# A change to a kernel

A Trainium2 kernel in Tile. Each change is traced through the code before it is run; then its result is given, and at the end why.

## The inputs

From the reference program:

~~~python
D_MODEL = 1024
BATCH = 1
SEQ = 512
DEPTH = 1
D_MIX = D_MODEL
D_S5 = D_MIX // 2
S5_GROUP = 16
N_S5_GROUPS = D_S5 // S5_GROUP
S5_STATE = 64
D_GDN = D_MIX - D_S5
GDN_HEAD_DIM = 128
N_GDN_HEADS = D_GDN // GDN_HEAD_DIM
CONV_WIDTH = 4
CHUNK = 64
D_IN = D_S5 + 4 * D_GDN + 2 * N_GDN_HEADS
N_EXPERT_GROUPS = 4
EXPERTS_PER_GROUP = 8
N_EXPERTS = N_EXPERT_GROUPS * EXPERTS_PER_GROUP
TOP_K_IN_GROUP = 2
D_EXPERT = D_MODEL // 4
N_MOD = 6
EPS = 1e-6
DEPTH_2 = 2
N_META = 16
BLOCK = 128
PAD = BLOCK - N_META
D_RNN = D_MODEL
LRU_BLOCKS = 8
LRU_BS = D_RNN // LRU_BLOCKS
LRU_C = 8.0
CONV_A = 4
N_Q_HEADS = 16
N_KV_HEADS = 2
HEAD_DIM = 64
Q_PER_KV = N_Q_HEADS // N_KV_HEADS
WINDOW = 128
Q_DIM = N_Q_HEADS * HEAD_DIM
KV_DIM = N_KV_HEADS * HEAD_DIM
EVEN_IN = 2 * D_RNN + Q_DIM + 2 * KV_DIM
EVEN_MIX = D_RNN + Q_DIM
D_SSM = 2 * D_MODEL
SSD_HEADDIM = 64
SSD_HEADS = D_SSM // SSD_HEADDIM
SSD_GROUPS = 8
SSD_HPG = SSD_HEADS // SSD_GROUPS
SSD_STATE = 128
CONV_C = 4
def setup_inputs(seed=0):
    out = dict(first_inputs(seed))
    for name, value in second_inputs(seed + 1).items():
        if name != "x":
            out[name + "_2"] = value
    return out
def setup_inputs(seed=0):
    import zlib
    import numpy as np
    out = dict(_drawn_inputs(seed))
    spreads = {}
    factors = {'norm1_g': 3.403,
     'lam_re': 64.0,
     'log_step': 101.464,
     's5_b_re': 158.568,
     's5_b_im': 150.832,
     's5_c_re': 167.456,
     's5_c_im': 157.536,
     'w_glu': 2.837,
     'b_glu': 64.0,
     'gdn_norm_g': 3.889,
     'l0_lru_b_a_2': 33.578,
     'l0_lru_b_x_2': 8.0,
     'l0_ffn_conv_b_2': 5.375,
     'l1_ssm_conv_b_2': 7.726,
     'l1_ffn_conv_b_2': 8.0,
     'norm2_g': 6.214,
     'lam_im': 35.304}
    for name, (base, spread) in spreads.items():
        noise = np.random.default_rng([zlib.crc32(name.encode()), seed]).standard_normal(out[name].shape)
        drawn = base * np.exp(spread * noise) if base else spread * noise
        out[name] = jnp.asarray(drawn.astype(out[name].dtype))
    for name, factor in factors.items():
        out[name] = (out[name] * factor).astype(out[name].dtype)
    return out
~~~

## The kernel

This version passes the check below. Parts that the changes do not touch are left out, as marked.

~~~python
from contextlib import ExitStack, contextmanager
import concourse.bass as bass
import concourse.tile as tile
from concourse import mybir
F32 = mybir.dt.float32
F32R = mybir.dt.float32r
BF16 = mybir.dt.bfloat16
I32 = mybir.dt.int32
U32 = mybir.dt.uint32
AF = mybir.ActivationFunctionType
ALU = mybir.AluOpType
AX = mybir.AxisListType
PSUM = bass.MemoryType.PSUM
DRAM = bass.MemoryType.DRAM
EPS = 1e-6
# ... lines 16 to 22 left out
class Stream:
    def __init__(self, kb, ra=4, sa=2):
        self.kb, self.ra, self.sa = kb, ra, sa
# ... lines 26 to 29 left out
    def plan(self, name, ap, split=True, width=128):
        self.units.append((name, ap, split, width))
# ... lines 32 to 41 left out
    def _split(self):
        i = self.ns
        name, ap, split, width = self.units[i]
        t, n = self.raw.pop(i)
# ... lines 46 to 56 left out
    def ensure(self, i):
        last = len(self.units) - 1
        while self.nd <= min(i + self.ra, last):
            self._load()
        if self.stop is not None:
            last = min(last, self.stop - 1)
        while self.ns <= min(i + self.sa, last):
            self._split()
    def take(self, name):
# ... lines 66 to 69 left out
        return self.parts.pop(i)
class PE:
    def __init__(self, tc):
        self.tc, self.fixed, self.last = tc, False, None
    def _add(self, ins):
        if self.fixed:
            if self.last is not None:
# ... lines 77 to 81 left out
    def fix(self, on):
        self.fixed, self.last = on, None
    def matmul(self, *a, **k):
        return self._add(self.tc.nc.tensor.matmul(*a, **k))
    def transpose(self, *a, **k):
        return self._add(self.tc.nc.tensor.transpose(*a, **k))
class KB:
# ... lines 89 to 113 left out
    def later(self, n):
        self.tc.cur_priority += n
        yield
        self.tc.cur_priority -= n
    def name(self, s):
        self.uid += 1
        return f"{s}_{self.uid}"
    def ps(self, tag="acc"):
        return self.pp.tile([128, self.nb, 512], F32, tag=tag, bufs=self.nps[tag], name=self.name("ps"))
    def aux(self):
        return self.ps("aux")
    def bank(self, tag):
        return self.pp.tile([128, 512], F32, tag=tag, bufs=self.nps[tag], name=self.name("pb"))
    def sb(self, shape, dt, tag, bufs):
        return self.sp.tile(shape, dt, tag=tag, bufs=bufs, name=self.name(tag))
    def phase(self, name):
        return self.tc.tile_pool(name=name, bufs=1, reuse_waits="tile")
    def x8(self, dt=F32):
        return self.sb([128, 8, T2], dt, "x8", 4)[:, :, :self.T]
    def row(self, pool, tag, bufs, dt=F32):
        return pool.tile([128, self.T], dt, tag=tag, bufs=bufs, name=self.name(tag))
    def consts(self, vecs, cst):
# ... lines 136 to 140 left out
        self.ident = self.C("ident")
# ... lines 142 to 155 left out
    def mm_step(self, ps, w, xh, xl, j, k, first, last):
# ... lines 157 to 159 left out
        for i, (t0, n) in enumerate(self.H):
            mm(ps[:m, i, :n], wh, xh(k)[:, t0:t0 + n], start=first, stop=False)
        for i, (t0, n) in enumerate(self.H):
            mm(ps[:m, i, :n], wh, xl(k)[:, t0:t0 + n], start=False, stop=False)
        for i, (t0, n) in enumerate(self.H):
            mm(ps[:m, i, :n], wl, xh(k)[:, t0:t0 + n], start=False, stop=last)
    def gemm(self, xh, xl, jobs, group=2, fine=False):
        i = 0
        while i < len(jobs):
            g = jobs[i:i + group]
            i += len(g)
            group_now = len(g)
            group = 1
            if group_now > 1:
                ws = [self.S.take(u[0][0]) for u, _ in g]
                pss = [self.ps() for _ in g]
                n = g[0][0][0][1]
                for k in range(n):
                    for w, ps in zip(ws, pss):
                        self.mm_step(ps, w, xh, xl, k, k, k == 0, k == n - 1)
                        if fine:
                            yield False
                for (u, evac), ps in zip(g, pss):
                    evac(ps)
                    yield True
            else:
                units, evac = g[0]
                ps = self.ps()
                tot = sum(n for _, n in units)
                k = 0
                for nm, n in units:
                    w = self.S.take(nm)
                    for j in range(n):
                        self.mm_step(ps, w, xh, xl, j, k, k == 0, k == tot - 1)
                        if fine:
                            yield False
                        k += 1
                evac(ps)
                yield True
    def square_into(self, acc, src, first, eng=None):
        nc = self.nc
        if first:
            nc.scalar.activation(acc, src, AF.Square)
            return
        t = self.sb([128, self.T], F32, "sq", 2)
        if len(acc.shape) == 3:
            t = self.hv(t)
# ... lines 207 to 212 stand in the diff
        if T % 128:
            starts.append(T - 128)
        m = len(starts)
        ps = self.aux()
        for c, s in enumerate(starts):
# ... lines 218 to 225 stand in the diff
        t = self.sb([128, 32], F32, "r1", 2)[:, :m]
        r = self.sb([128, 32], F32, "r2", 2)[:, :m]
        nc.gpsimd.tensor_tensor(r0, ms, self.C("mhalf")[:, :m], op=ALU.pow)
        nc.vector.tensor_tensor(t, r0, r0, op=ALU.mult)
        nc.vector.tensor_tensor(t, t, ms, op=ALU.mult)
        nc.vector.tensor_scalar(t, t, -0.5, 1.5, op0=ALU.mult, op1=ALU.add)
        nc.vector.tensor_tensor(r, r0, t, op=ALU.mult)
        return r
    def bcast(self, r, starts):
        nc = self.nc
        ps = self.aux()
        done = 0
        for c, s in enumerate(starts):
            e = s + 128
            while done < e:
                hi = done // self.H[0][1]
                off = done - hi * self.H[0][1]
                n = min(e - done, self.H[0][1] - off)
                self.pe.matmul(ps[:, hi, off:off + n], r[:, c:c + 1].to_broadcast([128, 128]),
                                 self.ident[:, done - s:done - s + n], start=True, stop=True)
                done += n
        return ps
    def residual(self, y, rps, h, gpre):
        nc = self.nc
        xh, xl = self.x8(F32R), self.x8(F32R)
        acc = self.sb([128, self.T], F32, "acc", 2)
# ... lines 252 to 262 left out
    def rstd_sb(self, acc, n):
        rp = self.rstd(acc, n)
        r = self.sb([128, self.T], F32, "rstd", 1)
        self.nc.scalar.activation(self.hv(r), self.pv(rp), AF.Copy)
# ... lines 267 to 281 left out
def ffn(kb, pool, lay, xh, xl, acc, state):
# ... lines 283 to 287 left out
    def conv_in(q, ps):
        x = kb.row(pool, "fx", 2)
        nc.vector.tensor_tensor(kb.hv(x), kb.pv(ps), kb.hv(box["r"]), op=ALU.mult)
        a = kb.row(pool, "fa", 3)
# ... lines 292 to 297 left out
        def f(ps):
            if "r" not in box:
                box["r"] = kb.rstd_sb(acc, D)
            a = conv_in(c, ps)
            nc.scalar.activation(a, a, AF.Gelu_apprx_tanh)
            gcur[c] = a
        return f
    def evac_u(c):
        def f(ps):
            a = conv_in(22 + c, ps)
            g = gcur.pop(c)
            nc.vector.tensor_tensor(a, a, g, op=ALU.mult)
            ah[c] = kb.row(pool, "ah", 12, F32R)
            al[c] = kb.row(pool, "al", 12, F32R)
            nc.scalar.activation(ah[c], a, AF.Copy)
            nc.vector.tensor_tensor(al[c], a, f32(ah[c]), op=ALU.subtract)
        return f
    def upjobs(cs):
        for c in cs:
            yield [(f"{lay}u{c}", 8)], evac_g(c)
            yield [(f"{lay}u{22 + c}", 8)], evac_u(c)
    yacc = kb.sb([128, T], F32, "acc", 2)
    kb.psum(3, 1)
    def evac_d(hf, m):
        def f(ps):
            y = box["y"]
            if hf == 0:
                nc.scalar.activation(kb.hv(y[:, m]), kb.pv(ps), AF.Copy)
                return
            nc.vector.tensor_tensor(kb.hv(y[:, m]), kb.pv(ps), kb.hv(y[:, m]), op=ALU.add)
            kb.square_into(yacc, y[:, m], m == 0)
            nc.scalar.activation(y[:, m], y[:, m], AF.Copy, scale=kb.V(f"{lay}_ffn_post_norm", m))
        return f
    X = (lambda k: xh[:, k], lambda k: xl[:, k])
    yield from kb.gemm(*X, list(upjobs(range(12))), group=2)
    y = box["y"] = kb.x8()
    state["y"] = lambda k: y[:, k]
    for hf in range(2):
        base = hf * 11
        jobs = [([(f"{lay}d{hf}{m}a", 6), (f"{lay}d{hf}{m}b", 5)], evac_d(hf, m)) for m in range(8)]
        yield from kb.gemm(lambda k: ah[base + k], lambda k: al[base + k], jobs, group=1)
        if hf == 0:
            yield from kb.gemm(*X, list(upjobs(range(12, 22))), group=1)
# ... lines 341 to 355 left out
    ts, tt, stt = kb.nc.vector.tensor_scalar, kb.nc.vector.tensor_tensor, kb.nc.vector.scalar_tensor_tensor
# ... lines 357 to 364 left out
        tt(out, out, r, op=ALU.mult)
# ... lines 366 to 369 left out
    tt(out, out, i.bitcast(F32), op=ALU.mult)
    ts(n, x, -87.3, None, op0=ALU.is_ge)
    tt(out, out, n, op=ALU.mult)
GELU_C = 0.7978845608028654
def gelu2(kb, out, x, t):
    nc = kb.nc
    nc.scalar.activation(t, x, AF.Square)
# ... lines 377 to 380 left out
def softplus(kb, out, x, t1, t2, t3):
    nc = kb.nc
    nc.scalar.activation(t1, x, AF.Abs)
    nc.scalar.activation(t1, t1, AF.Exp, scale=-1.0)
# ... lines 385 to 401 left out
def l0_mixer(kb, pool, xh, xl, acc, state):
# ... lines 403 to 405 left out
    X = (lambda k: xh[:, k], lambda k: xl[:, k])
    def lru(dt=F32):
        return kb.row(pool, "lru", 14, dt)
# ... lines 409 to 411 left out
    def load_wax(h):
        for w, n in enumerate(("l0_lru_w_a", "l0_lru_w_x")):
# ... lines 414 to 434 left out
    def evac_xr(j):
        def f(ps):
            if j % 4 == 0:
                load_wax(j // 4)
            x = kb.row(pool, "tx", 2)
            scaled(ps, x)
            c = kb.row(pool, "tc", 2)
            cw = lambda t: kb.V("l0_lru_conv_w", t * 8 + j)
            nc.scalar.activation(c, x, AF.Identity, bias=kb.V("l0_lru_conv_b", j), scale=cw(3))
            for s in (1, 2, 3):
                nc.vector.scalar_tensor_tensor(c[:, s:], x[:, :-s], cw(3 - s), c[:, s:], op0=ALU.mult, op1=ALU.add)
            if j % 2 == 0:
                R2[j // 2] = pt([128, 2, T], "S", 3)
            r = R2[j // 2][:, j % 2]
            mn = kb.row(pool, "tm", 1)
            U[j] = lru()
            for w, b in ((0, "l0_lru_b_a"), (1, "l0_lru_b_x")):
                for t0, n in kb.H:
                    p = kb.bank("g")[:, :n]
                    t = slice(t0, t0 + n)
                    nc.tensor.matmul(p, wax[w][:, 128 * (j % 4):128 * (j % 4) + 128], c[:, t], start=True, stop=True)
                    if w == 0:
                        nc.scalar.activation(mn[:, t], p, AF.Relu, bias=nb[:, j:j + 1], scale=-1.0)
                        nc.scalar.activation(r[:, t], p, AF.Abs, bias=kb.V(b, j))
                    else:
                        nc.scalar.activation(U[j][:, t], p, AF.Tanh, bias=hb[:, j:j + 1], scale=0.5)
            nc.scalar.activation(r, r, AF.Tanh, scale=0.5)
            nc.scalar.activation(mn, mn, AF.Exp, scale=-1.0)
            nc.vector.scalar_tensor_tensor(r, r, 1.0, mn, op0=ALU.add, op1=ALU.mult)
            nc.vector.scalar_tensor_tensor(U[j], U[j], 1.0, c, op0=ALU.add, op1=ALU.mult)
        return f
    def recurrence(js):
        A = {}
        R = R2[js[0] // 2]
        for j in js:
            A[j] = lru()
            r = R[:, j % 2]
            nc.scalar.activation(A[j], r, AF.Exp, scale=cneg(j))
            nc.scalar.activation(r, r, AF.Tanh, scale=cpos(j))
            q = kb.row(pool, "tm", 1)
            nc.scalar.activation(q, A[j], AF.Square)
# ... lines 476 to 480 left out
    khl = [pt([128, T], "khl", 2, F32R) for _ in range(2)]
# ... lines 482 to 487 left out
    def evac_k(ps):
        x = kb.row(pool, "tx", 2)
        scaled(ps, x)
        hilo(khl[0], khl[1], x)
    def evac_v(ps):
        scaled(ps, vf)
        p = kb.bank("g")
        nc.tensor.transpose(p[:16, :128], vf[:, 0:16], kb.ident)
        nc.scalar.activation(vmeta, p[:16, :128], AF.Copy)
    def evac_q(j):
        def f(ps):
            x = kb.row(pool, "tx", 2)
            scaled(ps, x)
            hilo(qh[:, j], ql[:, j], x)
        return f
    def heads3(dst, j, kv, t0, n, kk, N):
        r = slice(kv * 64, kv * 64 + 64)
        for i, (q, k) in enumerate(((qh, 0), (qh, 1), (ql, 0))):
# ... lines 506 to 509 left out
    def attention_meta():
        P = pt([128, 2, 16], "mP", 1)
        ps = [kb.bank("t") for _ in range(2)]
# ... lines 513 to 524 left out
        nc.vector.tensor_reduce(st[:, 0], P, axis=AX.X, op=ALU.max)
        nc.vector.tensor_tensor(st[:, 0], st[:, 0], s8, op=ALU.max)
        nc.vector.tensor_scalar(st[:, 1], st[:, 0], -0.125, None, op0=ALU.mult)
        for kv in range(2):
            nc.scalar.activation(P[:, kv], P[:, kv], AF.Exp, bias=st[:, 1, kv:kv + 1], scale=0.125,
                                 accum_out=st[:, 2, kv:kv + 1])
        nc.vector.tensor_tensor(s8, s8, st[:, 0], op=ALU.subtract)
        nc.scalar.activation(s8, s8, AF.Exp, scale=0.125)
# ... lines 533 to 535 left out
        ps = kb.bank("t").rearrange("p (a b) -> p a b", a=2)
        for kv in range(2):
            nc.vector.tensor_scalar(P[:, kv], P[:, kv], st[:, 3, kv:kv + 1], None, op0=ALU.mult)
            nc.tensor.transpose(ps[:16, kv, :128], P[:, kv], kb.ident)
# ... lines 540 to 547 left out
    def attention_block(i):
# ... lines 549 to 552 left out
        if lo > NMETA:
            kk = [pt([128, 256], "kcat", 2, F32R) for _ in range(2)]
# ... lines 555 to 563 left out
        ps = kb.bank("t")
        vh, vl = pt([128, 2, 128], "vh", 2, F32R), pt([128, 2, 128], "vl", 2, F32R)
        for c in ch:
            nc.tensor.transpose(ps[:kc[c], 128 * c:128 * c + 128], vv[:, 128 * c:128 * c + kc[c]], kb.ident)
# ... lines 568 to 571 left out
    def softmax(blk, kv, j0):
        t0, n, nk, kk, kc, ch, vh, vl, dist = blk
        S = pt([128, 4, 248], "S", 3)
# ... lines 575 to 584 left out
        nc.vector.tensor_reduce(m, S[:n, :, :nk], axis=AX.X, op=ALU.max)
# ... lines 586 to 588 left out
        for q in range(4):
            nc.scalar.activation(S[:n, q, :nk], S[:n, q, :nk], AF.Exp, bias=negm[:, q:q + 1], scale=0.125,
                                 accum_out=sm_[:, q:q + 1])
        nc.scalar.activation(es, es, AF.Exp, scale=0.125)
# ... lines 593 to 597 left out
    def values(blk, kv, j0, S):
        t0, n, nk, kk, kc, ch, vh, vl, dist = blk
        ph, pl = {}, {}
        for c in ch:
            ph[c], pl[c] = pt([128, 416], "ph", 3, F32R), pt([128, 416], "pl", 3, F32R)
            ps = kb.bank("t")
            for q in range(4):
                nc.tensor.transpose(ps[:kc[c], n * q:n * q + n], S[:n, q, 128 * c:128 * c + kc[c]], kb.ident[:n, :n])
# ... lines 606 to 608 left out
        for x, (v, p, c) in enumerate(terms):
# ... lines 610 to 614 left out
    def attention():
        todo = None
        for i in range(len(QB)):
            blk = attention_block(i)
            for kv in range(2):
                for j0 in (0, 4):
                    S = softmax(blk, kv, j0)
                    if todo:
                        values(*todo)
                    todo = (blk, kv, j0, S)
                    yield
        values(*todo)
        yield
    def evac_gate(j):
        def f(ps):
            x, q = kb.row(pool, "tx", 2), kb.row(pool, "tc", 2)
            scaled(ps, x)
            gelu2(kb, x, x, q)
            nc.vector.scalar_tensor_tensor(U[j], x, 0.5, U[j], op0=ALU.mult, op1=ALU.mult)
        return f
    kb.psum(2, 1, g=2)
    for j, _ in enumerate(kb.gemm(*X, [([(f"xr{j}", 8)], evac_xr(j)) for j in range(8)], group=2)):
        if j % 2 == 1:
            recurrence(range(j - 1, j + 1))
        yield
    yield from kb.gemm(*X, [([("k", 8)], evac_k), ([("v", 8)], evac_v)] +
                       [([(f"q{j}", 8)], evac_q(j)) for j in range(8)], group=1)
    kb.psum(2, 0, s=2, t=2)
    attention_meta()
    yacc = kb.sb([128, T], F32, "acc", 2)
    y = {}
    def evac_oa(m):
        def f(ps):
            y[m] = lru()
            nc.scalar.activation(kb.hv(y[m]), kb.pv(ps), AF.Copy)
        return f
    def evac_ob(m):
        def f(ps):
            nc.vector.tensor_tensor(kb.hv(y[m]), kb.pv(ps), kb.hv(y[m]), op=ALU.add)
            kb.square_into(yacc, y[m], m == 0)
            nc.scalar.activation(y[m], y[m], AF.Copy, scale=kb.V("l0_mix_post_norm", m))
        return f
    def rest():
        yield from kb.gemm(*X, [([(f"ga{j}", 8)], evac_gate(j)) for j in range(8)], group=1)
# ... lines 659 to 661 left out
        yield from kb.gemm(lambda k: yah[:, k], lambda k: yal[:, k],
                           [([(f"l0o0{m}", 8)], evac_oa(m)) for m in range(8)], group=1)
    fg = rest()
    for x, _ in enumerate(attention()):
        if x % 5 != 4:
            next(fg, None)
        yield
    yield from fg
    kb.psum(3, 1)
    yield from kb.gemm(lambda k: qh[:, k], lambda k: ql[:, k], [([(f"l0o1{m}", 8)], evac_ob(m)) for m in range(8)],
                       group=1)
# ... lines 673 to 688 left out
def l1_mixer(kb, pool, dram, xh, xl, acc, state):
    nc = kb.nc
    kb.psum(2, 1, s=2)
# ... lines 692 to 695 left out
    def row():
        return kb.row(pool, "row", 12)
    def scaled(ps, dst, m=128):
# ... lines 699 to 709 left out
    def evac_dt(ps):
        r = [row()[:32] for _ in range(6)]
# ... lines 712 to 716 left out
        nc.scalar.activation(na, kb.V("l1_a_log")[:32], AF.Exp)
        nc.vector.tensor_scalar(t1, sp, na, -1.0, op0=ALU.mult, op1=ALU.mult)
        for t0, n in CK:
            nc.vector.tensor_tensor_scan(cs[:, t0:t0 + n], kb.C("ones1")[:32].to_broadcast([32, n]), t1[:, t0:t0 + n],
                                         0.0, op0=ALU.mult, op1=ALU.add)
            nc.scalar.activation(t2[:, t0:t0 + n], cs[:, t0:t0 + n], AF.Exp, bias=cs[:, t0 + n - 1:t0 + n], scale=-1.0)
        nc.scalar.dma_start(cs_d, cs)
        nc.vector.tensor_tensor(t2, t2, sp, op=ALU.mult)
        nc.scalar.activation(t3, cs, AF.Exp)
# ... lines 726 to 728 left out
        for a, src in enumerate((sp, t2, cs)):
            for c, (t0, n) in enumerate(CK):
                nc.tensor.transpose(p4[:n, a, c], src[:, t0:t0 + n], kb.ident[:32, :32])
# ... lines 732 to 735 left out
    def evac_conv(key, q):
        def f(ps):
            x = kb.row(pool, "tx", 2)
            scaled(ps, x)
            c = row()
            cw = lambda t: kb.V("l1_ssm_conv_w", t * 32 + q)
            nc.scalar.activation(c, x, AF.Identity, bias=kb.V("l1_ssm_conv_b", q), scale=cw(3))
            for s in (1, 2, 3):
                nc.vector.scalar_tensor_tensor(c[:, s:], x[:, :-s], cw(3 - s), c[:, s:], op0=ALU.mult, op1=ALU.add)
            nc.scalar.activation(c, c, AF.Silu)
            R[key] = c
        return f
    def evac_z(q):
        def f(ps):
            c = row()
            scaled(ps, c)
            nc.scalar.activation(c, c, AF.Silu)
            R["z", q] = c
        return f
    def jobs():
        yield [("dt", 8)], evac_dt
        for g in range(8):
            yield [(f"B{g}", 8)], evac_conv(("B", g), 16 + g)
            yield [(f"C{g}", 8)], evac_conv(("C", g), 24 + g)
            for i in range(2):
                yield [(f"x{2 * g + i}", 8)], evac_conv(("x", 2 * g + i), 2 * g + i)
            for i in range(2):
                yield [(f"z{2 * g + i}", 8)], evac_z(2 * g + i)
    P = {}
    def prep(g):
        cd = pt([128, 4, 3], "cd", 2)
        P["cd", g] = cd
        for i in range(2):
# ... lines 769 to 776 left out
            for c, (t0, n) in enumerate(CK):
# ... lines 778 to 780 left out
            nc.scalar.activation(d[:, :, :L0], d[:, :, :L0], AF.Exp)
            nc.scalar.activation(d[:L1, :, L0:], d[:L1, :, L0:], AF.Exp)
            nc.scalar.activation(cd[:, 2 * i:2 * i + 2], bc[:, :, 227:428:100], AF.Exp)
            P["d", g, i] = d
    yh, yl = {}, {}
    Y = [kb.x8() for _ in range(2)]
    def ssd(g):
        B, C = R.pop(("B", g)), R.pop(("C", g))
        xs = [R.pop(("x", 2 * g + i)) for i in range(2)]
        ps = kb.bank("s").rearrange("p (c n) -> p c n", c=4)
        Bt = pt([128, 4, 128], "Bt", 1)
        for c in range(4):
            t0, n = CK[c]
            nc.tensor.transpose(ps[:n, c], B[:, t0:t0 + n], kb.ident)
        nc.scalar.activation(Bt[:, 0], ps[:, 0], AF.Copy)
        nc.scalar.activation(Bt[:L1, 1:], ps[:L1, 1:], AF.Copy)
        ps = kb.aux().rearrange("p a b -> p (a b)")[:, 84:84 + T]
# ... lines 798 to 808 left out
        for i in range(2):
            nc.tensor.transpose(p0[:, 128 * i:128 * i + 128], xs[i][:, :L0], kb.ident)
# ... lines 811 to 815 left out
        for i in range(2):
            p1 = kb.bank("s").rearrange("p (c n) -> p c n", c=4)
            for c in range(1, 5):
                t0, n = CK[c]
                nc.tensor.transpose(p1[:n, c - 1], xs[i][:, t0:t0 + n], kb.ident)
# ... lines 821 to 828 left out
        cd = P.pop(("cd", g))
        for c2 in range(2):
            ps = kb.bank("s")
            for c in (2 * c2, 2 * c2 + 1):
# ... lines 833 to 835 left out
                if c == 0:
                    nc.scalar.activation(pv[:, 0], st, AF.Copy)
                    continue
# ... lines 839 to 841 left out
        gacc = kb.sb([128, T], F32, "acc", 2)
        ys = []
        for i in range(2):
            d = P.pop(("d", g, i))
# ... lines 846 to 850 left out
            for c, (t0, n) in enumerate(CK):
# ... lines 852 to 859 left out
            t, e = kb.row(pool, "ty", 2), P.pop(("e", g, i))
            y = Y[g // 4][:, q % 8]
            ys.append(y)
# ... lines 863 to 865 left out
            nc.vector.tensor_tensor(y, y, R.pop(("z", q)), op=ALU.mult)
            kb.square_into(gacc, y, i == 0)
        rps = kb.rstd(gacc, 256)
        for y in ys:
            nc.vector.tensor_tensor(kb.hv(y), kb.hv(y), kb.pv(rps), op=ALU.mult)
    X = (lambda k: xh[:, k], lambda k: xl[:, k])
    for j, _ in enumerate(kb.gemm(*X, list(jobs()), group=2)):
# ... lines 873 to 876 left out
        yield
    yacc = kb.sb([128, T], F32, "acc", 2)
# ... lines 879 to 886 left out
    def evac_o(u, m):
        def f(ps):
            if u == 0:
                y[m] = row()
                nc.scalar.activation(kb.hv(y[m]), kb.pv(ps), AF.Copy)
                return
            nc.vector.tensor_tensor(kb.hv(y[m]), kb.pv(ps), kb.hv(y[m]), op=ALU.add)
            kb.square_into(yacc, y[m], m == 0)
            nc.scalar.activation(y[m], y[m], AF.Copy, scale=kb.V("l1_mix_post_norm", m))
        return f
    for u in range(2):
# ... lines 898 to 906 left out
        yield from kb.gemm(hi, lo, [([(f"l1o{u}{m}", 8)], evac_o(u, m)) for m in range(8)], group=1)
# ... lines 908 to 913 left out
class Ada:
    def __init__(self, kb, cs, mod):
        self.kb, self.cs, self.mod = kb, cs, mod
        self.ps = None
    def step(self, b, k):
        kb, nc = self.kb, self.kb.nc
        if k == 0:
            self.ps = kb.bank("ada")
        w = [kb.S.take(f"ada{b}{k}{hf}")[0] for hf in range(2)]
        for r in range(4):
            kb.pe.matmul(self.ps[32 * r:32 * r + 1], self.cs[:, k:k + 1],
                             w[r // 2][:, 512 * (r % 2):512 * (r % 2) + 512], start=k == 0, stop=k == 7)
        if k == 7:
            self.finish(b)
    def finish(self, b):
        kb, nc, ps = self.kb, self.kb.nc, self.ps
        rows = kb.sb([128, 512], F32, "acc", 2)
# ... lines 931 to 938 left out
        for i in range(4):
            kb.pe.transpose(pt[:, 128 * i:128 * i + 128], rows[:, 128 * i:128 * i + 128], kb.ident)
# ... lines 941 to 949 left out
class S5:
    def __init__(self, kb, pool, dram, big, tab):
        self.kb, self.pool, self.dram, self.nc = kb, pool, dram, kb.nc
# ... lines 953 to 959 left out
        tt = self.nc.vector.tensor_tensor
        tt(t[0], a[0], b[0], op=ALU.mult)
        tt(t[1], a[1], b[1], op=ALU.mult)
        tt(o[0], t[0], t[1], op=ALU.subtract)
        tt(t[0], a[0], b[1], op=ALU.mult)
        tt(t[1], a[1], b[0], op=ALU.mult)
        tt(o[1], t[0], t[1], op=ALU.add)
    def params(self):
        kb, nc, pt = self.kb, self.nc, self.pt
# ... lines 969 to 976 left out
        tt, ts, stt = nc.vector.tensor_tensor, nc.vector.tensor_scalar, nc.vector.scalar_tensor_tensor
        ei = pt([128, 32], "s5i", 1, I32)
        exp_small(kb, st, ls, t0, t1, ei)
        tt(ar, lr, st, op=ALU.mult)
        tt(ai, li, st, op=ALU.mult)
        exp_small(kb, mag, ar, t0, t1, ei)
        tt(rho, mag, mag, op=ALU.mult)
        tt(rho, rho, rho, op=ALU.mult)
        tt(rho, rho, rho, op=ALU.mult)
# ... lines 986 to 996 left out
        tt(t0, t0, t0, op=ALU.mult)
# ... lines 998 to 1009 left out
        tt(t0, lr, lr, op=ALU.mult)
        tt(t1, li, li, op=ALU.mult)
        tt(t0, t0, t1, op=ALU.add)
# ... lines 1013 to 1039 left out
        while k < 64:
# ... lines 1041 to 1061 left out
        tt(self.Dm, v[:, :, None].to_broadcast([16, 32, 16]),
           kb.ident[:16, None, :16].to_broadcast([16, 32, 16]), op=ALU.mult)
    def matrices(self, e):
        kb, nc, pt = self.kb, self.nc, self.pt
# ... lines 1066 to 1068 left out
        tt = nc.vector.tensor_tensor
# ... lines 1070 to 1080 left out
        ps = kb.bank("s").rearrange("p (g m) -> p g m", g=4)
        for i in range(4):
            nc.tensor.transpose(ps[:, i], BT[:, i].rearrange("p s h -> p (s h)"), kb.ident)
        B = pt([128, 4, 128], "s5B", 1)
        nc.scalar.activation(B, ps, AF.Copy)
        ps = kb.bank("s").rearrange("p (g m) -> p g m", g=4)
# ... lines 1087 to 1108 left out
        kb, nc, pt = self.kb, self.nc, self.pt
        B, G, T = M
        g = slice(4 * e, 4 * e + 4)
        tt = nc.vector.tensor_tensor
# ... lines 1113 to 1115 left out
        ps = kb.bank("s")
# ... lines 1117 to 1120 left out
        ps = kb.bank("s")
        nc.tensor.matmul(ps[:, :256], perm, V, start=True, stop=True)
        tt(v4(W), v4(ps[:, :256]), s, op=ALU.mult)
        tt(v4(V), v4(V), c, op=ALU.mult)
        tt(V, V, W, op=ALU.add)
# ... lines 1126 to 1129 left out
        ps = kb.bank("s")
# ... lines 1131 to 1134 left out
        tt(v4(V), v4(V), c, op=ALU.mult)
# ... lines 1136 to 1138 left out
        kb, nc, pt = self.kb, self.nc, self.pt
        B, G, T = M
        ps = kb.bank("s")
# ... lines 1142 to 1148 left out
    def row(self, q, r):
        nc, pt, kb = self.nc, self.pt, self.kb
        for e in (2 * q, 2 * q + 1):
            M = self.matrices(e)
            re = r[:, 4 * (e % 2):4 * (e % 2) + 4]
            self.outputs(q, e, re, self.states(e, re, M), M)
        y = self.Y[:, q].rearrange("p (t b) -> p t b", t=8)
        nc.scalar.dma_start(y, self.yd[q].rearrange("t h g b -> (h g) t b"))
        flat = self.Y[:, q]
        gelu2(kb, flat, flat, pt([128, 512], "s5g", 1))
        return flat
    def glu(self, ys):
        kb, nc, pt = self.kb, self.nc, self.pt
        z = kb.x8(F32R)
        zh, zl = ([z[:, 4 * i + q] for q in range(4)] for i in range(2))
        for q, y in enumerate(ys):
            nc.vector.tensor_scalar(y, y, 0.5, None, op0=ALU.mult)
            nc.scalar.activation(zh[q], y, AF.Copy)
            nc.vector.tensor_tensor(zl[q], y, f32(zh[q]), op=ALU.subtract)
        def evac(m):
            def f(ps):
                t = pt([128, 512], "s5g", 1)
                nc.scalar.activation(t, ps[:, 0], AF.Sigmoid, bias=kb.V("b_glu", m))
                nc.vector.tensor_tensor(t, ys[m], t, op=ALU.mult)
# ... lines 1173 to 1179 stand in the diff
        self.R = {}
    def pt(self, shape, tag, bufs, dt=F32):
        return self.pool.tile(shape, dt, tag=tag, bufs=bufs, name=self.kb.name(tag))
    def gates(self, ps):
        kb, nc, pt = self.kb, self.nc, self.pt
        tt = nc.vector.tensor_tensor
        ab = pt([128, 512], "gE", 1)[:36]
        nc.scalar.activation(ab, ps[:36, 0], AF.Copy)
        p = kb.bank("g")[:, :144].rearrange("p (c x) -> p c x", c=4)
        for c in range(4):
            kb.pe.transpose(p[:, c], ab[:, 128 * c:128 * c + 128], kb.ident[:36, :36])
        self.col = pt([128, 5, 4, 4], "gcol", 1)
        t = pt([128, 5, 4, 4], "gtmp", 1)
        x, sp, t1, t2, t3 = (t[:, i] for i in range(5))
        hb = lambda n: kb.V(n, 0, 4)[:, None].to_broadcast([128, 4, 4])
        tt(x, p[:, :, :4], hb("dt_bias"), op=ALU.add)
        nc.scalar.activation(t3, p[:, :, 32:36], AF.Tanh, scale=0.5)
        nc.vector.tensor_scalar(self.col[:, 1], t3, 0.5, 0.5, op0=ALU.mult, op1=ALU.add)
        softplus(kb, sp, x, t1, t2, t3)
        nc.scalar.activation(t1, hb("a_log"), AF.Exp)
        nc.vector.scalar_tensor_tensor(x, sp, -1.0, t1, op0=ALU.mult, op1=ALU.mult)
        p = kb.bank("g")[:, :32].rearrange("p (a c h) -> p a c h", a=2, c=4)
        flat = lambda ap: ap.rearrange("p c h -> p (c h)")
        kb.pe.matmul(flat(p[:, 0]), kb.C("tri"), flat(x), start=True, stop=True)
# ... lines 1204 to 1207 left out
        nc.scalar.activation(self.col[:, 2], t1, AF.Exp)
        nc.scalar.activation(self.col[:, 4], p[:, 1], AF.Exp)
        t = self.col[:, 3]
        nc.scalar.activation(t, g, AF.Exp)
        tt(t, t, self.col[:, 1], op=ALU.mult)
    def conv(self, key, q):
        kb, nc = self.kb, self.nc
        def f(ps):
            c = self.pt([128, 512], "gc", 4)
            p = ps[:, 0]
            cw = lambda t: kb.V("conv_w", t * 12 + q)
            with kb.tc.high_priority():
                nc.scalar.activation(c, p, AF.Copy, scale=cw(3))
                for s in (1, 2, 3):
                    nc.vector.scalar_tensor_tensor(c[:, s:], p[:, :-s], cw(3 - s), c[:, s:], op0=ALU.mult, op1=ALU.add)
            nc.scalar.activation(c, c, AF.Silu)
            self.R[key] = c
        return f
    def gate_z(self, h):
        def f(ps):
            z = self.pt([128, 512], "gz", 2)
            self.nc.scalar.activation(z, ps[:, 0], AF.Silu)
            self.R["z", h] = z
        return f
    def head(self, h):
        kb, nc, pt = self.kb, self.nc, self.pt
        tt = nc.vector.tensor_tensor
        c4 = lambda ap: ap.rearrange("p (c t) -> p c t", c=4)
        bank = lambda: c4(kb.bank("g"))
        row = lambda tag, bufs=1: c4(pt([128, 512], tag, bufs))
        cl = lambda i: self.col[:, i, :, h]
# ... lines 1239 to 1284 stand in the diff
            ps = bank()
            for c in range(4):
                if T is None:
                    kb.pe.transpose(ps[:, c], Lm[:, c], kb.ident)
                else:
                    kb.pe.matmul(ps[:, c], Lm[:, c], T[:, c], start=True, stop=True)
            W = row("gT", 2) if T is None else row("gW")
            tt(W, I4, ps, op=ALU.subtract)
# ... lines 1293 to 1299 stand in the diff
            if m < 128:
                p0 = bank()
                for c in range(4):
                    kb.pe.matmul(p0[:, c], TT[:, c], W[:, c], start=True, stop=True)
                T = row("gT", 2)
                nc.vector.tensor_copy(T, p0)
# ... lines 1306 to 1316 stand in the diff
            pv = kb.bank("g")[:, :256]
            kb.pe.matmul(pv[:, :128], TT[:, c], vb[:, c], start=True, stop=c == 0)
            if c:
# ... lines 1320 to 1325 stand in the diff
            if c < 3:
                kb.pe.matmul(pv[:, 128:], kt[:, c], vn, start=True, stop=True)
                S1 = pt([128, 128], "gS", 2)
                if c:
                    nc.vector.scalar_tensor_tensor(S1, S, cl(4)[:, c:c + 1], pv[:, 128:], op0=ALU.mult, op1=ALU.add)
                else:
                    nc.vector.tensor_copy(S1, pv[:, 128:])
                S = S1
            yield
        o = self.out(h)
# ... lines 1336 to 1342 stand in the diff
MIX1 = [("ab", 0)] + [(n, h) for h in range(4) for n in "kqvzu"]
def mix1_plan(S, a):
    w = a["w_in"]
    for k in range(8):
        ada_plan(S, a, 0, k)
    for j, (n, x) in enumerate(MIX1):
        if n == "ab":
            S.plan("ab", a["w_ab"], width=36)
        else:
            S.plan(f"{n}{x}", w[{"u": 0, "q": 4, "k": 8, "v": 12, "z": 16}[n] + x])
        if 3 <= j < 19:
            ada_plan(S, a, 1 + (j - 3) // 8, (j - 3) % 8)
    for m in range(4):
        S.plan(f"glu{m}", a["w_glu"][m])
    for m in range(8):
        S.plan(f"o1{m}", a["w_out"][m])
def mixer1(kb, pool, dram, mod, state):
    nc, a = kb.nc, kb.a
    kb.psum(2, 2, g=2, s=1, ada=1)
    def pt(shape, tag, bufs, dt=F32):
        return pool.tile(shape, dt, tag=tag, bufs=bufs, name=kb.name(tag))
    c1 = pt([128, C1W], "c1", 1)
    nc.scalar.dma_start(c1, a["c1"])
    kb.c1 = lambda n, i=0: c1[:, C1[n] + 128 * i:C1[n] + 128 * i + (1 if n == "sgn" else 128)]
# ... lines 1367 to 1372 left out
    for k in range(8):
        ada.step(0, k)
    acc = kb.sb([128, kb.T], F32, "acc", 2)
    for k in range(8):
        kb.square_into(acc, x[:, k], k == 0)
    rps = kb.rstd(acc, D)
# ... lines 1379 to 1383 left out
    for k in range(8):
        modulated(kb, x[:, k], k, s1[:, k:k + 1], mod[:, k:k + 1], xh, xl, x[:, k])
    X = (lambda k: xh[:, k], lambda k: xl[:, k])
    big = [kb.wp.tile([128, UNIT], F32, tag=t, bufs=kb.bw, name=kb.name("big")) for t in ("whi", "wlo")]
    with kb.later(3000):
        s5 = S5(kb, pool, dram, big, kb.sb([128, 8, T2], F32, "x8", 4))
    Y = s5.Y = state["Y"] = kb.x8()
    gdn = GDN(kb, pool, lambda h: Y[:, 4 + h])
    ys = {}
    def s5_row(h):
        def f(ps):
            r = s5.inputs(h, ps)
            with kb.later(3000):
                ys[h] = s5.row(h, r)
        return f
    def jobs():
        for n, h in MIX1:
            if n == "ab":
                f = gdn.gates
            elif n == "z":
                f = gdn.gate_z(h)
            elif n == "u":
                f = s5_row(h)
# ... lines 1407 to 1420 stand in the diff
    yh, yl = kb.x8(F32R), kb.x8(F32R)
    for k in range(8):
        nc.scalar.activation(yh[:, k], Y[:, k], AF.Copy)
        nc.vector.tensor_tensor(yl[:, k], Y[:, k], f32(yh[:, k]), op=ALU.subtract)
    state["hA"] = kb.sb([128, 8, T2], F32, "x8", 4)
    h = state["h"] = state["hA"][:, :, NMETA:]
    nc.scalar.dma_start(h, kb.a["x"])
    acc = state["acc"] = kb.sb([128, kb.T], F32, "acc", 2)
    def evac(m):
        def f(ps):
            nc.vector.scalar_tensor_tensor(h[:, m], ps[:, 0], mod[:, 16 + m:17 + m], h[:, m], op0=ALU.mult, op1=ALU.add)
            kb.square_into(acc, h[:, m], m == 0)
        return f
    yield from kb.gemm(lambda k: yh[:, k], lambda k: yl[:, k], [([(f"o1{m}", 8)], evac(m)) for m in range(8)], group=1)
NX = 4
def moe(kb, pool, mod, state):
    nc, a, tc = kb.nc, kb.a, kb.tc
    tt, ts, stt = nc.vector.tensor_tensor, nc.vector.tensor_scalar, nc.vector.scalar_tensor_tensor
    kb.psum(2, 2, g=1, u=2, t=1)
    def pt(shape, tag, bufs=1, dt=F32):
        return pool.tile(shape, dt, tag=tag, bufs=bufs, name=kb.name(tag))
    c2 = pt([128, C2W], "c2")
    nc.scalar.dma_start(c2, a["c2"])
# ... lines 1444 to 1449 left out
    def load(n):
        while pos[0] < min(n, len(order)):
# ... lines 1452 to 1456 left out
    h, acc = state["h"], state["acc"]
    rps = kb.rstd(acc, D)
# ... lines 1459 to 1467 left out
    mh, ml = (flat(kb.sb([128, 8, T2], F32R, "x8", 4)) for _ in range(2))
    for c in range(4):
        for hf in range(2):
            ps = kb.ps()[:, 0]
            for k in range(4):
                nc.tensor.transpose(ps[:, 128 * k:128 * k + 128], m[:, 4 * hf + k, 128 * c:128 * c + 128], kb.ident)
# ... lines 1474 to 1478 left out
    ps = kb.bank("g")[:, :144].rearrange("p (c e) -> p c e", c=4)
    for c in range(4):
        nc.tensor.transpose(ps[:, c], lr[:, 128 * c:128 * c + 128], kb.ident[:36, :36])
    lg = pt([128, 4, 36], "lg")
    nc.vector.tensor_copy(lg, ps)
    def first(o, x, top, rev, n):
# ... lines 1485 to 1487 left out
        nc.vector.tensor_reduce(t, o, axis=AX.X, op=ALU.max)
# ... lines 1489 to 1492 left out
    nc.vector.tensor_reduce(gm, gl, axis=AX.X, op=ALU.max)
    first(og, gl, gm, C("rev")[:, 4:], 4)
    tt(ge, gl, gm[:, :, None].to_broadcast([128, 4, 4]), op=ALU.subtract)
    nc.scalar.activation(ge, ge, AF.Exp)
    nc.vector.tensor_reduce(gs, ge, axis=AX.X, op=ALU.add)
    se = pt([128, 4, 4, 8], "se")
    tt(se, el, og[..., None].to_broadcast([128, 4, 4, 8]), op=ALU.mult)
    sel, o1, o2 = (pt([128, 4, 8], f"r8{i}") for i in range(3))
    nc.vector.tensor_reduce(sel, se.rearrange("p c g e -> p c e g"), axis=AX.X, op=ALU.add)
    nc.vector.tensor_reduce(v1, sel, axis=AX.X, op=ALU.max)
    first(o1, sel, v1, C("rev"), 8)
    stt(sel, o1, -1e30, sel, op0=ALU.mult, op1=ALU.add)
    nc.vector.tensor_reduce(v2, sel, axis=AX.X, op=ALU.max)
    first(o2, sel, v2, C("rev"), 8)
    tt(w1, v2, v1, op=ALU.subtract)
    nc.scalar.activation(w1, w1, AF.Exp)
    ts(t4, w1, 1.0, None, op0=ALU.add)
    tt(t4, t4, gs, op=ALU.mult)
    nc.vector.reciprocal(w0, t4)
    tt(w1, w1, w0, op=ALU.mult)
# ... lines 1513 to 1517 left out
    tt(Ob, OO[0], OO[1], op=ALU.add)
# ... lines 1519 to 1521 left out
    ps = kb.bank("g")[:, :160].rearrange("p (c e) -> p c e", c=5)
# ... lines 1523 to 1533 left out
    for i in range(2):
        tt(OO[i], OO[i], code, op=ALU.mult)
        nc.vector.tensor_reduce(sl[:, i], OO[i], axis=AX.X, op=ALU.add)
    rows = []
    for x, (src, tag) in enumerate(((sl[:, 0], "sq"), (sl[:, 1], "sq"), (w0, "acc"), (w1, "acc"))):
        rp = kb.bcast(src, [0, 128, 256, 384])
        r = kb.sb([128, 512], F32, tag, 2)
        nc.scalar.activation(r, rp[:, 0], AF.Copy)
        rows.append(r)
# ... lines 1543 to 1550 left out
    def gather(io, s, n):
# ... lines 1552 to 1556 left out
        out = [pt([128, 8, 128], "xs", 3) for _ in range(n // 128)]
        per = 512 // n
        for k0 in range(0, 8, per):
            ps = kb.bank("g").rearrange("p (k s) -> p k s", k=per)
            for k in range(per):
                f = slice(128 * (k0 + k), 128 * (k0 + k) + 128)
                for c in range(4):
                    for i, src in enumerate((mh, ml)):
                        nc.tensor.matmul(ps[:, k], src[:, c, f], P[:, c], start=c + i == 0, stop=c + i == 4)
            for i, o in enumerate(out):
                nc.scalar.activation(o[:, k0:k0 + per], ps[:, :, 128 * i:128 * i + 128], AF.Copy)
        return out
    def pair(xs, w, pc):
        ps = kb.bank("u")
# ... lines 1571 to 1586 left out
        for f in range(2):
            nc.tensor.transpose(p2[:, f], g[:, 128 * f:128 * f + 128], kb.ident)
# ... lines 1589 to 1601 left out
    def combine(parts, first):
        for f in range(8):
            ps = kb.aux()[:, 0]
            mm = [(y[:, 128 * f:128 * f + 128], PT) for yh, yl, PT in parts for y in (yh, yl)]
            for i, (y, PT) in enumerate(mm):
# ... lines 1607 to 1614 left out
    for p in range(16):
        j = p // 2
        w = []
        for e in (2 * p, 2 * p + 1):
            w.append([W.pop((e, u)) for u in range(6)])
        parts.append(pair(xs[j][p % 2], w, C("pcol")[:, p:p + 1]))
# ... lines 1621 to 1626 left out
        yield
    def items(cnt, wtag, bufs):
# ... lines 1629 to 1633 left out
        for x in range(2):
# ... lines 1635 to 1640 left out
            nc.vector.tensor_reduce(e, b, axis=AX.X, op=ALU.add)
            tt(b, b, cum, op=ALU.mult)
            nc.vector.tensor_reduce(pv, b, axis=AX.X, op=ALU.max)
# ... lines 1644 to 1665 left out
    for i in range(NX // 2):
        c = pt([128, 1], "cn", 2)
        nc.vector.memset(c, 2.0 * i)
        parts.append(items(c, "ew", ring))
# ... lines 1670 to 1674 left out
    nc.vector.tensor_reduce(nt, th, axis=AX.X, op=ALU.add)
    nc.vector.tensor_copy(ni, nt)
    yield
# ... lines 1678 to 1682 left out
def block1_end(kb, mod, state):
# ... lines 1684 to 1686 left out
    acc = kb.sb([128, kb.T], F32, "acc", 2)
# ... lines 1688 to 1690 left out
    rps = kb.rstd(acc, D)
# ... lines 1692 to 1696 left out
    acc = kb.sb([128, kb.T], F32, "acc", 2)
# ... lines 1698 to 1700 left out
def network(tc, a):
    with ExitStack() as ctx:
        kb = KB(tc, ctx, a)
        nc = kb.nc
        kb.consts(a["vec"], a["cst"])
        dram = ctx.enter_context(tc.tile_pool(name="dram", bufs=1, space=DRAM))
        mod = kb.cp.tile([128, 48], F32, name="mod")
        S = kb.S
# ... lines 1709 to 1715 left out
        def run(gen):
            for _ in gen:
                pass
# ... lines 1719 to 1726 left out
        xh, xl, acc = block1_end(kb, mod, st)
# ... lines 1728 to 1737 left out
        for lay in ("l0", "l1"):
            hd = spill(h, f"h_{lay}")
            with kb.phase(lay) as pool:
# ... lines 1741 to 1744 left out
                rps = kb.rstd(st["acc"], D)
# ... lines 1746 to 1749 left out
            rps = kb.rstd(st["acc"], D)
# ... lines 1751 to 1758 left out
def _vec_specs():
    s = []
    for l in ("l0", "l1"):
        for n in ("mix_pre_norm", "mix_post_norm", "ffn_pre_norm", "ffn_post_norm"):
            s.append((f"{l}_{n}", 8))
# ... lines 1764 to 1770 left out
def _layout():
# ... lines 1772 to 1777 left out
    for n, w in (("ident", 128), ("tri", 128), ("ones1", 1), ("mhalf", 32), ("mbias", 32), ("dist0", 120), ("dist1", 224),
# ... lines 1779 to 1801 left out
def pack(np, inp):
# ... lines 1803 to 1819 left out
    put("ident", np.eye(128, dtype=np.float32))
# ... lines 1821 to 1850 left out
    for i, m in enumerate(LV):
# ... lines 1852 to 1882 left out
    s5 = s5_order(np)
    d["w_in"] = wtiles(np, np.concatenate([wi[:, s5], wi[:, 512:2560]], 1))
# ... lines 1885 to 1887 left out
    d["w_glu"] = wtiles(np, g("w_glu")[s5][:, s5])
    d["w_out"] = wtiles(np, np.concatenate([g("w_out")[s5], g("w_out")[512:]], 0))
# ... lines 1890 to 1908 left out
def kernel(**inputs):
    import numpy as np
    import concourse.bacc as bacc
    from concourse.bass_utils import run_bass_kernel_spmd
# ... lines 1913 to 1924 left out
~~~

## The check

Each version is built for the chip and then run in the instruction-level simulator with its race detector on. The run must end, and the outputs must be finite and agree with the reference within bounds. A version can fail by a data race, a semaphore race, a deadlock, NaN or inf, wrong values, a read of memory that it has not written, or a refusal by the build. The simulator fills memory that was never written with NaN and refuses most reads of bytes that still belong to an earlier tile. Tile gives a tile its slot at its first write; tiles of one tag take their slots in the order in which the code first writes them, while other ready work may be reordered; a deadlock over slots is found when the kernel is built. The race detector takes semaphore waits and drains, with what follows from them, as order. Queue order serves between TensorE's matmuls and transposes, except in the row-tile case below; on another engine it does not order a compute instruction's write after an earlier compute instruction's read, whatever the distance. It also counts as data races, when nothing orders them, two engines on one PSUM bank and 32-partition quadrant, reads included; two matmuls from different row tiles of one tiling mode into one bank and quadrant; and two Pool instructions in which different Q7 cores both read or both write the same 16 partitions, the cores being counted from each operand's start partition. A wait on an engine's compute instruction covers its earlier compute instructions. Most reads of SBUF or PSUM bytes last written under another tensor's name are refused, padding included.

## Change 1, to the kernel above

~~~diff
--- before.py
+++ after.py
@@ -207,6 +207,8 @@
         nc.scalar.activation(t, src, AF.Square)
         (eng or nc.vector).tensor_tensor(acc, acc, t, op=ALU.add)
     def rstd(self, acc, n, eps=EPS):
+        return self.bcast(*self.rstd_cols(acc, n, eps))
+    def rstd_cols(self, acc, n, eps=EPS):
         nc = self.nc
         T = self.T
         starts = list(range(0, T - 127, 128))
@@ -218,8 +220,7 @@
             self.pe.matmul(ps[:, 0, c:c + 1], acc[:, s:s + 128], self.C("ones1"), start=True, stop=True)
         ms = self.sb([128, 8], F32, "ms", 2)
         nc.vector.tensor_scalar(ms[:, :m], ps[:, 0, :m], 1.0 / n, eps, op0=ALU.mult, op1=ALU.add)
-        r = self.rsqrt(ms[:, :m], m)
-        return self.bcast(r, starts)
+        return self.rsqrt(ms[:, :m], m), starts
     def rsqrt(self, ms, m):
         nc = self.nc
         r0 = self.sb([128, 32], F32, "r0", 2)[:, :m]
@@ -1173,7 +1174,8 @@
                 nc.scalar.activation(ys[m].rearrange("p (b t) -> p t b", t=8)[:, ::-1], t.rearrange("p (t b) -> p t b", t=8),
                                      AF.Copy)
             return f
-        yield from kb.gemm(lambda k: zh[k], lambda k: zl[k], [([(f"glu{m}", 4)], evac(m)) for m in range(4)], group=1)
+        yield from kb.gemm(lambda k: zh[k], lambda k: zl[k], [([(f"glu{m}", 4)], evac(m)) for m in range(4)], group=1,
+                           fine=True)
 class GDN:
     def __init__(self, kb, pool, out):
         self.kb, self.pool, self.nc, self.out = kb, pool, kb.nc, out
@@ -1239,46 +1241,61 @@
         colb = lambda i: self.col[:, i, :, h, None].to_broadcast([128, 4, 128])
         k, q, v, z = (self.R.pop((n, h)) for n in "kqvz")
         starts = [0, 128, 256, 384]
+        sq = {}
+        for n, x in (("k", k), ("q", q)):
+            sq[n] = kb.sb([128, 512], F32, "sq", 2)
+            nc.scalar.activation(sq[n], x, AF.Square)
+        rk = kb.rstd_cols(sq["k"], 1.0)
+        yield
         gb = c4(kb.bcast(cl(0), starts)[:, 0])
         E, Eb, eb = row("gE"), row("gEb"), row("geb")
         for c in range(4):
             nc.vector.tensor_scalar(E[:, c], gb[:, c], cl(0)[:, c:c + 1], 0.0, op0=ALU.subtract, op1=ALU.min)
+        nc.scalar.activation(E, E, AF.Exp)
         nc.scalar.activation(eb, gb, AF.Exp)
-        nc.scalar.activation(E, E, AF.Exp)
         tt(E, E, kb.C("tri")[:, None].to_broadcast([128, 4, 128]), op=ALU.mult)
+        yield
+        tt(k, k, kb.bcast(*rk)[:, 0], op=ALU.mult)
+        yield
+        rq = kb.rstd_cols(sq["q"], 1.0 / 128, 128 * EPS)
+        yield
         bb = c4(kb.bcast(cl(1), starts)[:, 0])
         tt(Eb, E, bb, op=ALU.mult)
-        for x, n, eps in ((k, 1.0, EPS), (q, 1.0 / 128, 128 * EPS)):
-            a = kb.sb([128, 512], F32, "sq", 2)
-            nc.scalar.activation(a, x, AF.Square)
-            rp = kb.rstd(a, n, eps)
-            tt(x, x, rp[:, 0], op=ALU.mult)
         k, q, v = c4(k), c4(q), c4(v)
+        yield
         ps = bank()
         for c in range(4):
             kb.pe.matmul(ps[:, c], k[:, c], k[:, c], start=True, stop=True)
         L = row("gL")
         tt(L, ps, Eb, op=ALU.mult)
-        ps = bank()
-        for c in range(4):
-            kb.pe.matmul(ps[:, c], k[:, c], q[:, c], start=True, stop=True)
-        QK = row("gQK")
-        tt(QK, ps, E, op=ALU.mult)
-        qd = row("gqd")
-        tt(qd, q, eb, op=ALU.mult)
-        ps = bank()
-        for c in range(4):
-            kb.pe.transpose(ps[:, c], v[:, c], kb.ident)
-        vb = row("gvb")
-        tt(vb, ps, colb(1), op=ALU.mult)
-        ps = bank()
-        for c in range(4):
-            kb.pe.transpose(ps[:, c], k[:, c], kb.ident)
-        kg, kt = row("gkg"), row("gkt")
-        tt(kg, ps, colb(3), op=ALU.mult)
-        tt(kt, ps, colb(2), op=ALU.mult)
+        yield
         I4 = kb.ident[:, None].to_broadcast([128, 4, 128])
         T = TT = None
+        todo = []
+        def f():
+            tt(q, q, c4(kb.bcast(*rq)[:, 0]), op=ALU.mult)
+        todo.append(f)
+        vb, kg, kt, QK, qd = (row(n) for n in ("gvb", "gkg", "gkt", "gQK", "gqd"))
+        def f():
+            ps = bank()
+            for c in range(4):
+                kb.pe.transpose(ps[:, c], v[:, c], kb.ident)
+            tt(vb, ps, colb(1), op=ALU.mult)
+        todo.append(f)
+        def f():
+            ps = bank()
+            for c in range(4):
+                kb.pe.transpose(ps[:, c], k[:, c], kb.ident)
+            tt(kg, ps, colb(3), op=ALU.mult)
+            tt(kt, ps, colb(2), op=ALU.mult)
+        todo.append(f)
+        def f():
+            ps = bank()
+            for c in range(4):
+                kb.pe.matmul(ps[:, c], k[:, c], q[:, c], start=True, stop=True)
+            tt(QK, ps, E, op=ALU.mult)
+            nc.gpsimd.tensor_tensor(qd, q, eb, op=ALU.mult)
+        todo.append(f)
         for lv, m in enumerate(LV):
             Lm = row("gLm", 2)
             tt(Lm, L, kb.c1("lm", lv)[:, None].to_broadcast([128, 4, 128]), op=ALU.mult)
@@ -1293,7 +1310,9 @@
             if T is None:
                 T, TT = W, row("gTT", 2)
                 tt(TT, I4, Lm, op=ALU.subtract)
+                yield
                 continue
+            yield
             p1 = bank()
             for c in range(4):
                 kb.pe.matmul(p1[:, c], W[:, c], TT[:, c], start=True, stop=True)
@@ -1306,11 +1325,15 @@
             TT = row("gTT", 2)
             nc.scalar.activation(TT, p1, AF.Copy)
             yield
+            if todo:
+                todo.pop(0)()
+                yield
         ps = bank()
         for c in range(4):
             kb.pe.matmul(ps[:, c], kg[:, c], TT[:, c], start=True, stop=True)
         kc = row("gkc")
         nc.scalar.activation(kc, ps, AF.Copy, scale=-1.0)
+        yield
         S = None
         po = bank()
         for c in range(4):
@@ -1320,6 +1343,7 @@
                 kb.pe.matmul(pv[:, :128], kc[:, c], S, start=False, stop=True)
             vn = pt([128, 128], "gvn", 2)
             nc.scalar.activation(vn, pv[:, :128], AF.Copy)
+            yield
             kb.pe.matmul(po[:, c], vn, QK[:, c], start=True, stop=c == 0)
             if c:
                 kb.pe.matmul(po[:, c], S, qd[:, c], start=False, stop=True)
@@ -1336,7 +1360,9 @@
         nc.scalar.activation(c4(o), po, AF.Copy)
         a = kb.sb([128, 512], F32, "sq", 2)
         nc.scalar.activation(a, o, AF.Square)
-        rp = kb.rstd(a, 128)
+        r = kb.rstd_cols(a, 128)
+        yield
+        rp = kb.bcast(*r)
         nc.vector.scalar_tensor_tensor(o, o, kb.V("gdn_norm_g"), rp[:, 0], op0=ALU.mult, op1=ALU.mult)
         tt(o, o, z, op=ALU.mult)
         yield
@@ -1407,14 +1433,29 @@
             else:
                 f = gdn.conv((n, h), {"q": 0, "k": 4, "v": 8}[n] + h)
             yield [(n if n == "ab" else f"{n}{h}", 8)], f
-    for j, _ in enumerate(kb.gemm(*X, list(jobs()), group=2)):
+    heads = []
+    def chain():
+        for g in heads:
+            yield from g
+    chain = chain()
+    j = 0
+    kb.pe.fix(True)
+    for done in kb.gemm(*X, list(jobs()), group=2, fine=True):
+        if not done:
+            if heads:
+                next(chain, None)
+            continue
         if MIX1[j][0] == "z":
-            for _ in gdn.head(MIX1[j][1]):
-                pass
+            heads.append(gdn.head(MIX1[j][1]))
         if 3 <= j < 19:
             ada.step(1 + (j - 3) // 8, (j - 3) % 8)
-        yield
-    yield from s5.glu([ys[q] for q in range(4)])
+        j += 1
+    for done in s5.glu([ys[q] for q in range(4)]):
+        next(chain, None)
+    for _ in chain:
+        pass
+    kb.pe.fix(False)
+    yield
 def out1(kb, mod, state):
     nc = kb.nc
     Y = state["Y"]
~~~

### Trace

1. Hunks in order.
 - `rstd` is split: `rstd_cols` (aux bank, `ms`, `r0`/`r1`/`r2`) returns the columns and `starts`, and `bcast` is called on them.
 - `rsqrt` result and `starts` become the return value.
 - `glu` passes `fine=True`, so its gemm also yields after each `mm_step`.
 - `head` start: squares of k and q (tag `sq`, 2 slots), yields, k scaled early, q scaled later. A `todo` list of four closures holds the q scaling, `vb`, `kg`/`kt` and `QK`/`qd`. `qd` moves to Pool.
 - Level loop: more yields, and one `todo` item per level after level 0.
 - Tail: yields after `kc`, after `vn`, and between `rstd_cols` and `bcast`.
 - `mixer1`: heads are appended to a list and a generator `chain` is advanced on every fine yield. `kb.pe.fix(True)` surrounds this part, and the chain is drained after `glu`.

2. `rstd_cols` split. `return self.bcast(*self.rstd_cols(acc, n, eps))` unpacks exactly `(r, starts)`. With T=512, starts are 0,128,256,384 and m=4. `ms[:, :4]` and `r[:, :4]` fit. `rq` is made by the fourth advance and used in the first closure. Of the `r2` tiles within the head, only `rk` precedes it, and `rk` is consumed at the third advance, so two slots suffice there. That part holds.

3. Yields of one head, counted. Before the level loop:
 - after `rk`: 1
 - after the `tri` multiply: 2
 - after scaling k: 3
 - after `rq`: 4
 - after `k, q, v = c4(...)`: 5
 - after `L`: 6

 `LV` itself is on an omitted line. The branch `if m < 128` makes the last level 128, and doubling from 2 gives seven levels.
 - Level 0 yields once before `continue`: 7.
 - Levels 1 to 4 yield after W, after TT and after a closure: 3 each, giving 19.
 - Levels 5 and 6 yield twice each: 23.
 - After `kc`: 24.
 - The `c` loop yields after `vn` and at its end, so 8 in all: 32.
 - After `rstd_cols(a, 128)`: 33.
 - After `tt(o, o, z)`: 34.

 A head therefore has 34 yields, and the 35th advance ends it.

4. Can the `gc` ring lock up? `conv` takes `gc` with 4 slots. Head 0 holds k0, q0, v0, and k1 takes the fourth. q1 needs a slot of one of head 0's tiles; the last reader of k0 is the fourth closure, at advance 19. From the end of z0 the gemm gives 8 fine yields for u0, 8 for k1 and 8 for q1, so q1's evacuation stands after advance 24. The reads of k0 and the PE work before them are in code before q1's write. v1 comes after advance 32, and q0 is also last read at 19. No cycle appears here, even with PE order fixed.

5. Bank use. `po` holds one `g` bank over the `c` loop and `pv` takes the other. Neither the gemm (`acc`), Ada (`ada`) nor the printed `s5` lines (`s`) takes a `g` bank between the yields; `gates` runs before any head exists. `po[:, c]` opens with start=True and its second matmul follows with start=False. The next pair starts only after that, and clearing bits does not clear data. The yield after `vn` lies before the opening matmul, and interleaved gemm matmuls target other banks. This closes.

6. The Pool instruction `nc.gpsimd.tensor_tensor(qd, q, eb, op=ALU.mult)`. q is a `gc` SBUF tile, eb and qd are pool rows in SBUF; all are fp32, and no operand is in PSUM. q was scaled by the first closure, eb was written at advance 2. The instruction is legal, and Tile orders it against VectorE.

7. Closures. Each `f` is appended before the name is rebound, so the four functions are distinct. Names k, q, v, E, eb are bound in `head` and not rebound afterwards; `ps` is local. `bcast(*rq)[:, 0]` is [128,512], and `c4` gives it the shape of q. Levels 1 to 4 empty the list before `kc` needs `kg`. These values are right for a head that runs.

8. Does the driver advance every head? The generator is:
 `for g in heads:` / `yield from g`
 It is first advanced once `heads` is non-empty. `if heads: next(chain, None)` guards only the empty beginning. Job indices: ab=0, k0=1, q0=2, v0=3, z0=4, u0=5, k1=6, q1=7, v1=8, z1=9. The first gemm group is ab with k0; then `group = 1` makes every later job single, with 8 fine yields each. At z0's True, j=4, `heads` becomes [head 0].

9. The advances before the next append: u0 gives 1–8, k1 9–16, q1 17–24, v1 25–32, z1 33–40. Head 1 is appended only at z1's True, after advance 40. By step 3, advance 34 reaches head 0's last yield. At advance 35 `yield from g` returns and the for loop asks the list iterator for index 1 while the list has length 1. The iterator is exhausted, so `chain` returns.

10. Can the chain revive? A finished generator stays finished. `next(chain, None)` returns None silently on advances 36 to 40 and on every later one. Appending heads 1, 2 and 3 to the list changes nothing. In `for done in s5.glu(...)` the same call gives None, and `for _ in chain: pass` runs zero times. Fewer levels than seven would only end the chain earlier; six more yields would be needed merely to reach 40, that is three more levels than a 128-wide doubling has. The finding does not depend on the exact count.

11. What then lacks a writer? `gdn = GDN(kb, pool, lambda h: Y[:, 4 + h])`, so `head(h)` is what writes `Y[:, 4+h]` through `nc.scalar.activation(c4(o), po, AF.Copy)`. Head 0 writes Y[:,4]. The S5 part writes Y[:,0..3] through `self.Y[:, q]` and the `glu` evacuation to `ys[m]`. Y[:,5], Y[:,6] and Y[:,7] receive no write in any printed line.

12. The reader is `out1`: `nc.scalar.activation(yh[:, k], Y[:, k], AF.Copy)` for k in range(8). At k=5 it reads bytes of a fresh `x8` tile nobody wrote. Tag `x8` has four slots shared with other tiles, so those bytes either belong to an earlier tile or were never written. The simulator refuses the former and the latter holds NaN. This happens on every schedule.

13. Could something earlier stop it? Unread k, q, v, z tiles of heads 1 to 3 have only their conv or Silu accessors, so their slots free and no wait is left hanging. Unstarted generators emit no instruction. No space grows, since the row tags and buffer counts are as before.

14. Weighing: the ring, banks, closures and the Pool multiply close. The generator that ends before head 1 is queued is certain, and it leaves three of eight Y slices unwritten before `out1` reads them. Forecast: a read of unwritten or foreign bytes in `out1`, ahead of the NaN or wrong values that could follow from it.

Verdict before the run: it reads memory that it has not written, or goes out of bounds (chance of passing: 4 in 100).

### Result

The version read memory that it had not written, or went out of bounds.

~~~text
RuntimeError: Attempt to read data for sbuf tensor x8_35_554 (id: 62) accessed memory that's potentially conflicting with
  - x8_3_89 (line 128, 
~~~

## Trying a fix

Steps 9 to 12 found it: `x8_35_554` (id 62) is likely the mixer's Y, with slices 5 to 7 unwritten; `x8_3_89`, allocated at line 128 in `sb`, is an earlier tile likely in that slot. The message is cut after "line 128, ". The chain must outlive an empty queue.

~~~diff
--- before.py
+++ after.py
@@ -1436,6 +1436,8 @@
     heads = []
     def chain():
-        for g in heads:
-            yield from g
+        for h in range(4):
+            while len(heads) <= h:
+                yield
+            yield from heads[h]
     chain = chain()
     j = 0
~~~

The chain now idles from advance 35 to 40 and starts head 1 at 41, as heads 2 and 3 do 40 later each. All four are queued before the drain, so it ends, and Y[:,4..7] are written before `out1`. The new risk is that heads 1 to 3 now run interleaved under the fixed PE order; by the trace's counts `gc` with 4 slots and `gz` with 2 still suffice. Left-out lines keep some doubt. Chance of passing: 88 in 100.

The patched version passed the check.

The pass confirms that waiting for each head ends the fault and that the drain terminates; the patched version was not run on a chip. The patch cures it, and heads still overlap the gemm. Step 4 counted `gc` alone, but the same counts serve `gz`: head 0 reads its z tile by advance 34, and the z tile of head 2, the third of that tag, is written after advance 80. The forecast's "35 to 40" rests on the left-out `LV`, but the waiting loop does not.

## Why change 1 failed

The rule is Python's: a `for` over a list stops once the next index is past the list's present end, and a generator that has returned never resumes, so `next(chain, None)` hides its end. Before the change, `for _ in gdn.head(MIX1[j][1])` ran each head to its end right after its z job, so no queue could run dry. By the code a chip would be harmed too: three heads are never computed and stale bytes enter the output projection (not run).

The trace in hindsight. The forecast was right. Steps 9 and 10 decided it: 40 advances before the second append against 34 yields, and a generator that cannot revive. Step 3 rested on the left-out `LV`, inferred from `if m < 128`; step 10 covered that by showing that three further levels would be needed. Step 12 left open whether the bytes were foreign or never written; the message points to an earlier tile's. The ring, bank and closure findings of steps 4, 5 and 7 fit the pass of the patched version, which keeps those lines and runs all four heads.

To carry over. When work is interleaved by a generator that iterates over a list still being filled, count the advances before the next append against the yields left in the items already queued: if the list runs dry once, the generator ends and later items are silently dropped.
